# A change to a kernel

A Trainium2 kernel in raw Bass. Each change is traced through the code before it is run; then its result is given, and at the end why.

## The inputs

From the reference program:

~~~python
D_MODEL = 1024
BATCH = 1
SEQ = 1024
DEPTH = 1
GRID_W = 64
CTX_LEN = 256
N_MOD = 6
DIFF_HEADS = 4
DIFF_DH = 64
DIFF_VD = 2 * DIFF_DH
ATTN_WIDTH = DIFF_HEADS * DIFF_VD
HY_WIDTH = D_MODEL - ATTN_WIDTH
HY_ORDER = 2
HY_DIRS = 2
HY_EMB_DIM = 33
HY_BANDS = (HY_EMB_DIM - 1) // 2
HY_FILTER_ORDER = 64
HY_DECAY_TARGET = 1e-2
HY_FAST_DECAY_PCT = 0.3
HY_SLOW_DECAY_PCT = 1.5
Q_COLS = DIFF_HEADS * 2 * DIFF_DH
K_COLS = Q_COLS
V_COLS = ATTN_WIDTH
HY_COLS = (HY_ORDER + 1) * HY_WIDTH
IN_COLS = Q_COLS + K_COLS + V_COLS + HY_COLS
MIX_WIDTH = ATTN_WIDTH + HY_WIDTH
D_FF = 2816
SHORT_CONV = 3
ROPE_BASE = 10000.0
QBLOCK = 128
EPS = 1e-6
F32 = jnp.float32
CHUNK = 64
LEFT_CHUNKS = 8
HEAD_DIM = 64
N_HEADS_A = 8
N_HEADS_B = 8
WIDTH_A = N_HEADS_A * HEAD_DIM
WIDTH_B = N_HEADS_B * HEAD_DIM
MAX_REL = 128
N_REL = 2 * MAX_REL + 1
QUERY_BLOCK = 128
CONV_WIDTH = 3
IN_WIDTH = 3 * WIDTH_A + 3 * WIDTH_B + 2 * D_MODEL
_drawn_inputs = setup_inputs
def setup_inputs(seed=0):
    out = dict(first_inputs(seed))
    for name, value in second_inputs(seed + 1).items():
        if name != "x":
            out[name + "_2"] = value
    return out
def setup_inputs(seed=0):
    import zlib
    import numpy as np
    out = dict(_drawn_inputs(seed))
    spreads = {}
    factors = {'b_mod': 3.11,
     'norm_mix': 8.0,
     'norm_ffn': 8.0,
     'lam_q1': 8.0,
     'lam_k1': 8.0,
     'lam_q2': 5.138,
     'lam_k2': 22.221,
     'subln': 8.0,
     'hy_conv_b': 5.324,
     'hy_freq': 8.0,
     'hy_norm': 8.0,
     'ffn_conv_b': 8.0,
     'norm1_g_2': 5.795,
     'q_norm_g_2': 8.0,
     'k_norm_g_2': 8.0,
     'rel_bias_2': 6.343,
     'norm2_g_2': 3.804,
     'ffn_conv_b_2': 7.855}
    for name, (base, spread) in spreads.items():
        noise = np.random.default_rng([zlib.crc32(name.encode()), seed]).standard_normal(out[name].shape)
        drawn = base * np.exp(spread * noise) if base else spread * noise
        out[name] = __import__('jax').numpy.asarray(drawn.astype(out[name].dtype))
    for name, factor in factors.items():
        out[name] = (out[name] * factor).astype(out[name].dtype)
    return out
~~~

## The kernel

This version passes the check below. Parts that the changes do not touch are left out, as marked.

~~~python
from contextlib import ExitStack
import math
import numpy as np
import concourse.bass as bass
from concourse import mybir
F32 = mybir.dt.float32
F32R = mybir.dt.float32r
ALU = mybir.AluOpType
ACT = mybir.ActivationFunctionType
AX = mybir.AxisListType
DFF = 2816
NF = DFF // 128
NH_F = NF // 2
EPS = 1e-6
# ... lines 15 to 62 left out
    def mark(self, *key):
        self.count += self.by
        assert self.final or key not in self.value, key
        assert not self.final or self.value[key] == self.count, key
        self.value[key] = self.count
        return self.sem, self.by
    def at(self, *key):
        assert not self.final or key in self.value, key
        return self.sem, self.value.get(key, self.by)
# ... lines 72 to 76 left out
    def then_inc(self, *a):
        return self
# ... lines 79 to 85 left out
    def wait_ge(self, sem, value):
        if self.seen.get(id(sem), 0) < value:
            self.seen[id(sem)] = value
            self.x.wait_ge(sem, value)
# ... lines 90 to 102 left out
        self.reciprocal, self.memset = x.reciprocal, x.memset
# ... lines 104 to 111 left out
class Stage:
# ... lines 113 to 115 left out
    def every(self):
        return [s for s in (self.pe, self.act, self.dve, self.pool) if s.final]
def after(e, *signals):
    for s in signals:
        e.wait_ge(*s.last())
# ... lines 121 to 167 left out
def blk(i, n=128):
    return slice(i * n, (i + 1) * n)
def pairs_start():
    order = [("mlp", i) for i in range(3)]
# ... lines 172 to 178 left out
def pe_start(k, e):
    s, PS, H = k.start, k.PS, k.H
    P = k.pairs_start
    free = {b: [] for b in range(8)}
    def claim(b):
        for x in free[b]:
            e.wait_ge(*x)
# ... lines 186 to 197 left out
        free[b] = [s.dve.at("arg", i, 0)]
# ... lines 199 to 248 left out
def act_start(k, e):
    s, PS, H = k.start, k.PS, k.H
    P = k.pairs_start
# ... lines 252 to 317 left out
def dve_start(k, e):
    s, PS, H = k.start, k.PS, k.H
    P = k.pairs_start
# ... lines 321 to 327 left out
    lamb = k.lamb
    e.wait_ge(*s.act.at("lam"))
    e.tensor_tensor(lamb[:, 2:3], lamb[:, 1:2], lamb[:, 0:1], ALU.subtract).then_inc(*s.dve.mark("lam", 0))
    e.wait_ge(*s.dve.at("lam", 0))
    e.tensor_scalar(lamb[:, 3:4], lamb[:, 2:3], LAM_INIT, None, ALU.subtract).then_inc(*s.dve.mark("lam", 1))
# ... lines 333 to 455 left out
def slots_qkv():
    order = [("v", i) for i in range(4)] + [("vc",)]
# ... lines 458 to 463 left out
def pairs_qkv():
    order = []
# ... lines 466 to 473 left out
    before = k.slots_qkv[key][1]
# ... lines 475 to 480 left out
def pe_qkv(k, e, free):
    s, PS, H, Hc = k.qkv, k.PS, k.H, k.Hc
    P = k.pairs_qkv
    def claim(b):
        for x in free[b]:
            e.wait_ge(*x)
# ... lines 487 to 501 left out
    free[6] = [k.start.act.at("lam")]
    free[7] = [k.start.dve.at("modc")]
# ... lines 504 to 528 left out
    free[0], free[1] = [s.dve.at("vc")], [s.act.at("vc")]
    def rope(n):
        sl = k.slots_qkv["rope", n, 0][0]
# ... lines 532 to 545 left out
        free[b] = free[b + 1] = [s.act.at("rope", n)]
# ... lines 547 to 567 left out
        free[b] = free[b + 1] = [s.dve.at("hy", n, 1)]
# ... lines 569 to 573 left out
    free[7] = [s.dve.at("modx")]
    return free
def act_qkv(k, e):
    s, PS, H, Hc = k.qkv, k.PS, k.H, k.Hc
    P = k.pairs_qkv
    after(e, *k.start.every())
    for i in range(8):
        for h in range(2):
            e.wait_ge(*s.dve.at("x", i, h))
            e.activation(H[:, 0, i, blk(h, 512)], k.X[:, i, blk(h, 512)], ACT.Identity, bias=k.modx[:, i:i + 1]).then_inc(*s.act.mark("x_hi", i, h))
    after(e, *k.st_ko)
    for i in range(8):
        e.wait_ge(*s.dve.at("c", i))
        e.activation(Hc[:, 0, i, :], k.xc[:, i, :], ACT.Identity, bias=k.modc[:, i:i + 1]).then_inc(*s.act.mark("c_hi", i))
# ... lines 588 to 593 left out
    for i in range(0, 8, 2):
        sl = k.slots_qkv["v", i // 2][0]
        e.activation(k.ev[:, sl, 512:1024], PS[:, i + 1, :], ACT.Copy).then_inc(*s.act.mark("v", i))
# ... lines 597 to 600 left out
    e.activation(k.ev[:, k.slots_qkv["vc",][0], 512:1024], PS[:, 1, :], ACT.Copy).then_inc(*s.act.mark("vc"))
    for n in range(8):
        split_high(k, e, unit + 3)
        unit += 1
# ... lines 605 to 611 stand in the diff
    for n in range(12):
        split_high(k, e, unit + 3)
        unit += 1
        ev_free(k, e, ("hy", n))
        e.wait_ge(*s.pe.at("hy", n))
        o = k.ev[:, k.slots_qkv["hy", n][0], :]
        e.activation(o, k.two(P["hy", n]), ACT.Identity, bias=k.small[:, cb + n:cb + n + 1], scale=k.small[:, cw + 12 + n:cw + 13 + n]).then_inc(*s.act.mark("hy", n))
# ... lines 619 to 621 left out
def dve_qkv(k, e):
    s, PS, H, Hc = k.qkv, k.PS, k.H, k.Hc
    P = k.pairs_qkv
    after(e, *k.start.every())
    def x_low(i, h):
        e.wait_ge(*s.act.at("x_hi", i, h))
        e.scalar_tensor_tensor(H[:, 1, i, blk(h, 512)], k.X[:, i, blk(h, 512)], k.modx[:, i:i + 1], H[:, 0, i, blk(h, 512)].bitcast(F32),
                               ALU.add, ALU.subtract).then_inc(*s.dve.mark("x_lo", i, h))
    def c_low(i):
        e.wait_ge(*s.act.at("c_hi", i))
        e.scalar_tensor_tensor(Hc[:, 1, i, :], k.xc[:, i, :], k.modc[:, i:i + 1], Hc[:, 0, i, :].bitcast(F32),
                               ALU.add, ALU.subtract).then_inc(*s.dve.mark("c_lo", i))
    for n in range(17):
        if n < 16:
            i, h = n // 2, n % 2
            x = k.X[:, i, blk(h, 512)]
            e.scalar_tensor_tensor(x, x, k.gsc[:, i:i + 1], k.Rx[:, blk(h, 512)], ALU.mult, ALU.mult).then_inc(*s.dve.mark("x", i, h))
# ... lines 639 to 652 left out
    for i in range(0, 8, 2):
        sl = k.slots_qkv["v", i // 2][0]
        e.tensor_copy(k.ev[:, sl, 0:512], PS[:, i, :]).then_inc(*s.dve.mark("v", i))
# ... lines 656 to 677 left out
    e.tensor_copy(k.ev[:, k.slots_qkv["vc",][0], 0:512], PS[:, 0, :]).then_inc(*s.dve.mark("vc"))
    def rope(n):
# ... lines 680 to 682 left out
        for h in range(2):
            sl = blk(h, 512)
            e.wait_ge(*s.pe.at("rope", n, h))
            e.tensor_tensor(k.ev[:, a, sl], PS[:, 6, :], k.rope[:, 1, sl], ALU.mult).then_inc(*s.dve.mark("rsin", n, h))
        e.wait_ge(*s.dve.at("rsin", n, 1))
        e.tensor_tensor(k.ev[:, a, :], k.ev[:, a, :], k.ev[:, b, :], ALU.add).then_inc(*s.dve.mark("radd", n))
    for n in range(8):
# ... lines 690 to 693 left out
        if n >= 4:
            sl = k.slots_qkv["kc", n][0]
            ev_free(k, e, ("kc", n))
            e.wait_ge(*s.pe.at("kc", n))
            e.tensor_copy(k.ev[:, sl, 0:256], PS[:, P["kc", n], 0:256]).then_inc(*s.dve.mark("kc", n))
# ... lines 699 to 703 left out
    for n in range(12):
# ... lines 705 to 707 left out
        w0, w2 = k.small[:, cw + n:cw + n + 1], k.small[:, cw + 24 + n:cw + 25 + n]
        e.wait_ge(*s.act.at("hy", n))
        e.scalar_tensor_tensor(o[:, 1:1024], p[:, 0:1023], w0, o[:, 1:1024], ALU.mult, ALU.add).then_inc(*s.dve.mark("hy", n, 0))
# ... lines 711 to 721 left out
    e.tensor_tensor(k.modx[:, 16:48], k.mv[:, 0, 16:48], k.small[:, b0 + 16:b0 + 48], ALU.add).then_inc(*s.dve.mark("modx"))
    e.wait_ge(*s.dve.at("modx"))
    e.scalar_tensor_tensor(k.gsc[:, 16:24], k.modx[:, 32:40], 1.0, k.small[:, nf:nf + 8], ALU.add, ALU.mult).then_inc(*s.dve.mark("g_ffn"))
# ... lines 725 to 735 stand in the diff
        sl = k.slots_qkv[key][0]
        before = k.slots_qkv[key][1]
        if before and not (before[0] == "rope" and before[2] == 1):
            e.wait_ge(*k.st_ev[sl].at(*before))
        e.dma_start(dst, src).then_inc(*k.st_ev[sl].mark(*key))
# ... lines 741 to 750 stand in the diff
        e.wait_ge(*s.act.at("v", i))
        store(("v", i // 2), k.d_v[2 + i:4 + i].rearrange("t p n -> p t n"), k.ev[:, sl, :].rearrange("p (t n) -> p t n", t=2))
    e.wait_ge(*s.dve.at("vc"))
    e.wait_ge(*s.act.at("vc"))
    store(("vc",), k.d_v[0:2].rearrange("t p n -> p t n"), k.ev[:, k.slots_qkv["vc",][0], :].rearrange("p (t n) -> p t n", t=2))
    def rope(n):
        a, b = k.slots_qkv["rope", n, 0][0], k.slots_qkv["rope", n, 1][0]
        e.wait_ge(*k.in_rope.last())
        e.wait_ge(*s.act.at("rope", n))
        ev_free(k, e, ("rope", n, 1))
        e.tensor_tensor(k.ev[:, b, :], k.ev[:, a, :], k.rope[:, 0, :], ALU.mult).then_inc(*s.pool.mark("rcos", n))
# ... lines 762 to 773 left out
    for n in range(8):
        e.wait_ge(*k.st_ev[k.slots_qkv["rope", n, 0][0]].at("rope", n, 0))
# ... lines 776 to 779 left out
    for n in range(12):
        e.wait_ge(*s.dve.at("hy", n, 1))
        store(("hy", n), k.d_hy[n], k.ev[:, k.slots_qkv["hy", n][0], :])
def sp_qkv(k, e):
    load_weights(k, e, 37)
    after(e, *k.start.every(), *k.st_ko)
    e.dma_start(k.xc, k.A["ctxT"].rearrange("k p n -> p k n")).then_inc(*k.in_ctx.mark(1))
# ... lines 787 to 864 stand in the diff
        e.wait_ge(*k.st_ev[k.slots_qkv["hy", n][0]].at("hy", n))
# ... lines 866 to 964 stand in the diff
        for x in free[b]:
            e.wait_ge(*x)
    for o in range(2):
        for c in range(4):
# ... lines 969 to 973 left out
            x.then_inc(*s.pe.mark("turn", o, c))
# ... lines 975 to 988 left out
        for ft in range(8):
            j, uh, ul = take(k, e, "dinv", ft)
            e.wait_ge(*s.dve.at("q_lo", o, ft))
            for c in range(4):
# ... lines 993 to 997 left out
                if ft == 7:
                    x.then_inc(*s.pe.mark("inv", o, c))
# ... lines 1000 to 1007 left out
def act_hyena(k, e):
    s, PS, H, QR = k.hyena, k.PS, k.H, k.QR
    after(e, *k.att1.every())
    unit = k.unit_hyena
    for o in range(2):
        for b in range(8):
            pm, st = b // 4, b % 4
            if o:
                e.wait_ge(*s.pe.at("inv", 0, 3))
            e.wait_ge(*s.pe.at("turn", o, 3))
            e.activation(H[:, 0, 4 + st, blk(pm, 512)], PS[:, b, :], ACT.Copy).then_inc(*s.act.mark("p_hi", o, b))
# ... lines 1019 to 1042 left out
def dve_hyena(k, e):
    s, PS, H, QR = k.hyena, k.PS, k.H, k.QR
# ... lines 1045 to 1047 left out
    for o in range(2):
# ... lines 1049 to 1062 left out
        for b in range(8):
            pm, st = b // 4, b % 4
# ... lines 1065 to 1124 left out
                e.tensor_scalar(r, PS[:, 6 + c // 2, :], 1.0 / 512, EPS, ALU.mult, ALU.add).then_inc(*s.dve.mark("norm", c // 2))
# ... lines 1126 to 1135 left out
def pool_hyena(k, e):
    s, QR = k.hyena, k.QR
    z, tp, kt, H = k.z, k.tp, k.kt, k.H
# ... lines 1139 to 1149 left out
    for o in range(2):
        for c in range(3):
# ... lines 1152 to 1155 left out
            if c >= 2:
                e.wait_ge(*s.pe.at("turn", o, c - 2))
# ... lines 1158 to 1160 left out
            e.tensor_tensor(tp[:, c % 2, 512:1024], z[:, c, 0:512], z[:, c, 1023:511:-1], ALU.subtract).then_inc(*s.pool.mark("minus", o, c))
        load_k(o, 0)
        for ft in range(8):
# ... lines 1164 to 1171 left out
            e.tensor_tensor(c_, c_, ki, ALU.subtract).then_inc(*s.pool.mark("q", o, ft, 1))
# ... lines 1173 to 1183 left out
    for h in range(2):
        for c in (1, 3):
            e.wait_ge(*s.act.at("hi", h, c))
            e.wait_ge(*s.dve.at("out", h, c))
            e.tensor_tensor(H[:, 1, 4 + c, blk(h, 512)], z[:, c, blk(h, 512)], H[:, 0, 4 + c, blk(h, 512)].bitcast(F32),
                            ALU.subtract).then_inc(*s.pool.mark("lo", h, c))
def sp_hyena(k, e):
    load_weights(k, e, k.unit_hyena + 3)
# ... lines 1192 to 1198 stand in the diff
    def __init__(self, s, units, x_src, gate, tmp, R, acc, X, tok, begun, first, gcol, shcol, first_pair):
        self.s, self.units, self.x_src, self.gate = s, units, x_src, gate
        self.tmp, self.R, self.acc, self.X = tmp, R, acc, X
# ... lines 1202 to 1204 left out
def pe_out(k, e, O, free):
    s, PS, H = O.s, k.PS, k.H
    def claim(b):
        for x in free[b]:
            e.wait_ge(*x)
# ... lines 1210 to 1224 left out
    if O.begun:
        for h in range(2):
            claim(6 + h)
            e.wait_ge(*k.hyena.dve.at("sum", 3))
            e.matmul(PS[:, 6 + h, :], k.ones[:, :], k.tp[:, 0, blk(h, 512)], start=True, stop=True).then_inc(*s.pe.mark("hy_norm", h))
# ... lines 1230 to 1244 left out
    for h in range(2):
        claim(h)
        e.wait_ge(*s.dve.at("acc7", h))
        e.matmul(PS[:, h, :], k.ones[:, :], O.acc[:, blk(h, 512)], start=True, stop=True).then_inc(*s.pe.mark("norm", h))
        free[h] = [s.dve.at("norm", h)]
# ... lines 1250 to 1265 left out
    s, PS = O.s, k.PS
# ... lines 1267 to 1306 left out
    s, H = O.s, k.H
# ... lines 1308 to 1326 left out
    s, H, PS = O.s, k.H, k.PS
# ... lines 1328 to 1342 left out
            e.tensor_scalar(r, PS[:, g, :], 1.0 / 1024, EPS, ALU.mult, ALU.add).then_inc(*s.dve.mark("norm", g))
# ... lines 1344 to 1354 left out
    s, H = O.s, k.H
# ... lines 1356 to 1363 left out
class Ffn:
    def __init__(self, s, up, down, second, gate, X, hid, cv, hs, acc, O, first):
        self.s, self.up, self.down, self.second, self.gate = s, up, down, second, gate
        self.X, self.hid, self.cv, self.hs, self.acc, self.O, self.first = X, hid, cv, hs, acc, O, first
# ... lines 1368 to 1372 left out
    def order(self, fh):
        return [(2 * ((1 + 22 * (fh + 1)) % 4) + q) % 8 for q in range(8)]
def pe_ffn(k, e, F, free):
    s, PS, H = F.s, k.PS, k.H
    def claim(b):
        for x in free[b]:
            e.wait_ge(*x)
# ... lines 1380 to 1391 left out
        free[b] = free[b + 1] = [s.dve.at("conv", f, 1) if ab == 0 or F.second else s.dve.at("hid", fh, i)]
# ... lines 1393 to 1427 left out
    s, PS = F.s, k.PS
# ... lines 1429 to 1434 left out
        e.activation(to, k.two(F.pair(fh, i, ab)), ACT.Identity, bias=k.small[:, cb + f:cb + f + 1], scale=w).then_inc(*s.act.mark("conv", f))
# ... lines 1436 to 1488 left out
    s, PS = F.s, k.PS
# ... lines 1490 to 1580 left out
    s, f, PS = k.mid, F.s, k.PS
    b = mid_banks(F)
    def claim(b):
        for x in free[b]:
            e.wait_ge(*x)
# ... lines 1586 to 1593 left out
    free[b[0]], free[b[1]], free[b[2]] = [s.dve.at("m1", 0)], [s.dve.at("g", 0)], [s.dve.at("m1", 1)]
    free[F.order(1)[0]] = [s.dve.at("g", 1)]
    return free
def act_mid(k, e, F):
    s, H = k.mid, k.H
# ... lines 1599 to 1612 left out
    s, f, H, PS = k.mid, F.s, k.H, k.PS
# ... lines 1614 to 1629 left out
            e.tensor_scalar(r, PS[:, bx, :], EPS / 1024, EPS * EPS, ALU.mult, ALU.add).then_inc(*s.dve.mark("eps", g))
# ... lines 1631 to 1650 left out
    s, H = k.mid, k.H
# ... lines 1652 to 1667 left out
def slots_proj2():
    order = [("v", vs, i) for vs in range(2) for i in range(4)]
    for n in range(8):
        order += [("n", n), ("n2", n)]
    order += [("p", n) for n in range(8, 32)]
    return {key: (i % 6, order[i - 6] if i >= 6 else None) for i, key in enumerate(order)}
def ev2_free(k, e, key):
    before = k.slots_proj2[key][1]
# ... lines 1676 to 1681 left out
def pe_proj2(k, e, free):
    s, PS, H = k.proj2, k.PS, k.H
    def claim(b):
        for x in free[b]:
            e.wait_ge(*x)
# ... lines 1687 to 1700 left out
    def square_sums(n):
        sl = k.slots_proj2["n2", n][0]
# ... lines 1703 to 1718 left out
        free[b] = free[b + 1] = [s.act.at("p", n)]
# ... lines 1720 to 1722 left out
def act_proj2(k, e):
    s, PS = k.proj2, k.PS
# ... lines 1725 to 1734 left out
    for n in range(32):
# ... lines 1736 to 1746 left out
        key = ("n", n) if n < 8 else ("p", n)
# ... lines 1748 to 1750 left out
    s, PS = k.proj2, k.PS
# ... lines 1752 to 1781 left out
    at = k.in_pair[s]
# ... lines 1783 to 1786 left out
def pool_proj2(k, e):
    s = k.proj2
    def store(key, dst, src):
        sl, before = k.slots_proj2[key]
# ... lines 1791 to 1808 left out
    for n in range(8, 32):
        if n == 16:
# ... lines 1811 to 1813 left out
            for m in range(16):
                key = ("n", m) if m < 8 else ("p", m)
# ... lines 1816 to 1824 left out
NS = 5
# ... lines 1826 to 1831 left out
def turns_att2():
    out, n = {}, 0
    for j, (br, h, t) in enumerate(JOBS):
        for c in range(0, span(br, t)[1] // 128, 4):
            out[j, c] = (4 + n % 2, "dve" if br == 0 and (n + 1) % 3 == 0 else "act")
            n += 1
    return out
# ... lines 1839 to 1863 left out
def pe_att2(k, e, free):
    s, PS = k.att2, k.PS
    def claim(b):
        for x in free[b]:
            e.wait_ge(*x)
    def scores(j):
        br, h, t = JOBS[j]
        lo, n = span(br, t)
        b, pn = 2 * (j % 2), 4 * br + h // 2
        e.wait_ge(*k.in_pair[pn % 2].at(pn, 3))
        e.wait_ge(*k.proj2.pool.at("zero", 1))
        for a in range(0, n, 512):
            w = min(512, n - a)
            claim(b + a // 512)
            x = e.matmul(PS[:, b + a // 512, 0:w], k.q2[:, pn % 2, h % 2, blk(t)], k.k2[:, pn % 2, lo * 128 + a:lo * 128 + a + w], start=True, stop=True)
        free[b] = free[b + 1] = [s.dve.at("biased", j) if br == 0 else s.act.at("take", j)]
        x.then_inc(*s.pe.mark("s", j))
    def turn(j):
        br, h, t = JOBS[j]
        lo, n = span(br, t)
        src = k.E2[:, j % NS, :] if br == 0 else k.Sc[:, j % NS, :]
        e.wait_ge(*s.dve.at("w", j))
        for c in chunks_att2(j):
            m = min(4, n // 128 - c)
            b = k.turns_att2[j, c][0]
            claim(b)
            for q in range(m):
                x = e.transpose(PS[:, b, blk(q)], src[:, blk(c + q)], k.ident[:, :])
            x.then_inc(*s.pe.mark("turn", j, c))
            free[b] = [turned(k, j, c)]
    def values_of(j):
        br, h, t = JOBS[j]
        gr, p, r0 = t // 4, h // 2, 64 * (h % 2)
        pn, ob = 4 * br + p, 6 + t // 4
        for i in range(j - 3, j + 1):
            for c in chunks_att2(i):
                e.wait_ge(*turned(k, i, c))
        claim(ob)
        kbs = list(range(4 * gr + 4))
        if gr == 1 and br == 0:
            kbs = [4, 0, 1, 2, 3, 5, 6, 7]
        for kb in kbs:
            i0, i1 = max(0, kb - 4 * gr), min(3, kb + 4 - 4 * gr) if br == 0 else 3
            cols = slice(i0 * 128, (i1 + 1) * 128)
            x = e.matmul(PS[r0:r0 + 64, ob, cols], k.v2[:, pn % 2, kb, r0:r0 + 64], k.WT2[:, kb, cols], start=(kb == kbs[0]), stop=(kb == kbs[-1]),
                         skip_group_check=True)
        x.then_inc(*s.pe.mark("pv", j))
        if h % 2:
            free[ob] = [s.dve.at("o_lo", j)]
# ... lines 1913 to 1920 left out
def act_att2(k, e):
    s, PS, H = k.att2, k.PS, k.H
    st, E, Sc = k.st2, k.E2, k.Sc
    after(e, *k.proj2.every(), *k.st_ev)
    def exponents(j):
        br, h, t = JOBS[j]
        n = span(br, t)[1]
        if br == 0:
            ev = E[:, j % NS, 0:n]
            e.wait_ge(*s.dve.at("max", j))
            e.activation(ev, ev, ACT.Exp, bias=st[:, j % NS, 1:2], accum_out=st[:, j % NS, 2:3]).then_inc(*s.act.mark("exp", j))
            return
        p = k.two(2 * (j % 2))[:, 0:n]
        if j >= NS:
            for c in chunks_att2(j - NS):
                e.wait_ge(*s.pe.at("turn", j - NS, c))
        e.wait_ge(*s.dve.at("ones"))
        e.wait_ge(*s.pe.at("s", j))
        e.activation(E[:, j % NS, 1024 - n:1024], p, ACT.Sigmoid, scale=-0.125).then_inc(*s.act.mark("keep", j))
        e.wait_ge(*s.dve.at("biased", NJ // 2 - 1))
        e.activation(Sc[:, j % NS, 0:n], p, ACT.Sigmoid, scale=0.125).then_inc(*s.act.mark("take", j))
    def turn(j):
        br, h, t = JOBS[j]
        lo, n = span(br, t)
        for c in chunks_att2(j):
            b, eng = k.turns_att2[j, c]
            if eng != "act":
                continue
            m = min(4, n // 128 - c)
            if j >= 4:
                e.wait_ge(*s.pe.at("pv", j // 4 * 4 - 1))
            e.wait_ge(*s.pe.at("turn", j, c))
            e.activation(k.WT2[:, lo + c:lo + c + m, blk(t % 4)], PS[:, b, 0:m * 128].rearrange("p (k n) -> p k n", k=m), ACT.Copy).then_inc(*s.act.mark("turn", j, c))
    def leave(j):
        br, h, t = JOBS[j]
        if h % 2 == 0:
            return
        gr = t // 4
        e.wait_ge(*s.pe.at("pv", j))
        e.activation(H[:, 0, 4 * br + h // 2, blk(gr, 512)], PS[:, 6 + gr, :], ACT.Copy).then_inc(*s.act.mark("o_hi", j))
# ... lines 1961 to 1967 left out
def dve_att2(k, e):
    s, PS, H = k.att2, k.PS, k.H
    st, E, Sc, B = k.st2, k.E2, k.Sc, k.B
    after(e, *k.proj2.every(), *k.st_ev)
    e.memset(E[:, :, 1024:1025], 1.0).then_inc(*s.dve.mark("ones"))
    def biased(j):
# ... lines 1974 to 1977 left out
        ev = E[:, j % NS, 0:n]
# ... lines 1979 to 1985 left out
        e.tensor_reduce(st[:, j % NS, 0:1], ev, AX.X, ALU.max).then_inc(*s.dve.mark("max_raw", j))
        e.wait_ge(*s.dve.at("max_raw", j))
        e.tensor_scalar(st[:, j % NS, 1:2], st[:, j % NS, 0:1], -1.0, None, ALU.mult).then_inc(*s.dve.mark("max", j))
    def finish(j):
        br, h, t = JOBS[j]
        n = span(br, t)[1]
        if br == 0:
            ev = E[:, j % NS, 0:n]
# ... lines 1994 to 2004 left out
    def turn(j):
        br, h, t = JOBS[j]
        lo, n = span(br, t)
        for c in chunks_att2(j):
            b, eng = k.turns_att2[j, c]
            if eng != "dve":
                continue
            m = min(4, n // 128 - c)
            if j >= 4:
                e.wait_ge(*s.pe.at("pv", j // 4 * 4 - 1))
            e.wait_ge(*s.pe.at("turn", j, c))
            e.tensor_copy(k.WT2[:, lo + c:lo + c + m, blk(t % 4)], PS[:, b, 0:m * 128].rearrange("p (k n) -> p k n", k=m)).then_inc(*s.dve.mark("turn", j, c))
    def leave(j):
        br, h, t = JOBS[j]
        if h % 2 == 0:
            return
        gr = t // 4
        e.wait_ge(*s.act.at("o_hi", j))
        e.tensor_tensor(H[:, 1, 4 * br + h // 2, blk(gr, 512)], PS[:, 6 + gr, :], H[:, 0, 4 * br + h // 2, blk(gr, 512)].bitcast(F32),
                        ALU.subtract).then_inc(*s.dve.mark("o_lo", j))
# ... lines 2025 to 2033 left out
def pool_att2(k, e):
    s, E, Sc = k.att2, k.E2, k.Sc
# ... lines 2036 to 2050 left out
    s, PS, H = k.branch, k.PS, k.H
    def claim(b):
        for x in free[b]:
            e.wait_ge(*x)
# ... lines 2055 to 2069 left out
    s, H = k.branch, k.H
# ... lines 2071 to 2077 left out
def dve_branch(k, e):
    s, H = k.branch, k.H
# ... lines 2080 to 2084 left out
    for n in range(8):
        split_low(k, e, k.unit_branch + n + 2)
        sl = 2 * (n % 2)
# ... lines 2088 to 2095 left out
def pool_branch(k, e):
    s, H = k.branch, k.H
    after(e, *k.att2.every(), *k.st_ev)
    def load(n):
        for br in range(2):
            sl = 2 * (n % 2) + br
# ... lines 2102 to 2115 left out
    free = pe_start(k, e)
    free = pe_qkv(k, e, free)
    free = pe_att1(k, e, free)
    free = pe_hyena(k, e, free)
    free = pe_out(k, e, k.O1, free)
    free = pe_ffn(k, e, k.F1, free)
    free = pe_mid(k, e, k.F1, free)
    free = pe_proj2(k, e, free)
    free = pe_att2(k, e, free)
    free = pe_branch(k, e, free)
    free = pe_out(k, e, k.O2, free)
# ... lines 2127 to 2191 left out
def build(nc, A, OUT):
    with ExitStack() as ctx:
# ... lines 2194 to 2197 left out
        k.start, k.qkv, k.att1, k.hyena = Stage(sem, "start"), Stage(sem, "qkv"), Stage(sem, "att1"), Stage(sem, "hyena")
# ... lines 2199 to 2201 left out
        k.high, k.low = Signal(sem("weights_high")), Signal(sem("weights_low"))
        landed = []
        def dma(name):
            landed.append(Signal(sem(name), 16))
# ... lines 2206 to 2212 left out
        k.in_head = [dma(f"in_head{i}") for i in range(2)]
# ... lines 2214 to 2219 left out
        k.nothing = (k.low.sem, 1)
# ... lines 2221 to 2226 left out
        k.H = keep("H", [128, 2, 8, 1024], F32R)
# ... lines 2228 to 2230 left out
        k.ident, k.ones = keep("ident", [128, 128]), keep("ones", [128, 128])
        k.modx, k.modc, k.gsc = keep("modx", [128, 48]), keep("modc", [128, 16]), keep("gsc", [128, 40])
        k.lamb, k.csl, k.sg, k.lt = keep("lamb", [128, 8]), keep("csl", [128, 8, 2]), keep("sgc", [128, 16]), keep("lt", [64, 2])
        rest = place[0]
        def stage(at, *tensors):
            out = []
            for name, shape, dt in tensors:
                out.append(nc.alloc_sbuf_tensor_at(name, shape, dt, offset=rest + at))
                at += -(-4 * math.prod(shape[1:]) // 32) * 32
            assert rest + at <= nc.sbuf_usable_end, (name, rest + at)
            return out
        k.X, k.Rx, k.Rc = stage(0, ("Xp", [128, 8, 1024], F32), ("Rx", [128, 1024], F32), ("Rc", [128, 256], F32))
        k.w4, k.dl, k.zf, k.w1, k.w23, k.fcol, k.h3, k.win, k.hw, k.eo, k.ks, k.ko = stage(
            37888, ("w4", [128, 2048], F32), ("dl", [128, 2048], F32), ("zf", [33, 1024], F32), ("w1", [33, 64], F32),
            ("w23", [128, 256], F32), ("fcol", [128, 16], F32), ("h3", [128, 512], F32), ("win", [128, 2, 1024], F32),
            ("hw", [128, 2, 1024], F32), ("eo", [128, 2, 1024], F32), ("ks", [128, 2, 512], F32), ("ko", [128, 4, 512], F32))
        k.mlp_arg, k.mlp_turn = k.win[:, 0, 0:512], k.win[:, 1, 0:512]
# ... lines 2248 to 2262 stand in the diff
            X, acc = stage(0, (f"X{n}", [128, 8, 1024], F32), (f"acc{n}", [128, 1024], F32))
            tmp, R = stage(36864, (f"tmp{n}", [128, 2, 1024], F32), (f"R{n}", [128, 1024], F32))
            hid, cv, hs = stage(36864, (f"hid{n}", [128, NH_F, 1024], F32), (f"cv{n}", [128, 2, 1024], F32), (f"hs{n}", [128, 3, 2, 512], F32R))
            return X, acc, tmp, R, hid, cv, hs
        k.q2, k.k2, k.v2, k.B = stage(0, ("q2", [128, 2, 2, 1024], F32), ("k2", [128, 2, 1024], F32), ("v2", [128, 2, 8, 128], F32), ("B2", [128, 8, 640], F32))
        k.ev2, k.Rk, k.bones = stage(53248, ("ev2", [128, 6, 1024], F32), ("Rk", [128, 2, 1024], F32), ("bones", [128, 128], F32))
# ... lines 2269 to 2271 left out
        k.PS = ctx.enter_context(nc.psum_tensor("PS", [128, 8, 512], F32))
        k.mv = k.PS[:, 7, 0:96].rearrange("p (j c) -> p c j", c=2)
        def two(b):
            return k.PS[:, b:b + 2, :].rearrange("p a n -> p (a n)")
# ... lines 2276 to 2279 left out
        k.two, k.sm = two, sm
        k.d_K, k.d_q, k.d_k = scr("scr_K", [16, 128, 1024]), scr("scr_q", [4, 128, 1024]), scr("scr_k", [4, 128, 1280])
        k.d_v, k.d_hy, k.d_x = scr("scr_v", [10, 128, 512]), scr("scr_hy", [12, 128, 1024]), scr("scr_x", [8, 128, 1024])
        k.d_qk2, k.d_v2, k.d_g = scr("scr_qk2", [16, 128, 1024]), scr("scr_v2", [2, 8, 128, 512]), scr("scr_g", [16, 128, 1024])
        k.sched = schedule()
        k.split = [j for j, (name, _) in enumerate(k.sched) if name not in WHOLE]
        k.order = {j: m for m, j in enumerate(k.split)}
        names = [name for name, _ in k.sched]
# ... lines 2288 to 2297 stand in the diff
        X, acc, tmp, R, hid, cv, hs = residual(1)
        k.O1 = Out(k.out1, "wout", A["xT"], lambda n: k.modx[:, 16 + n:17 + n], tmp, R, acc, X, at_qkv, 3, names.index("wout"),
                   lambda i: k.gsc[:, 16 + i:17 + i], lambda i: k.modx[:, 24 + i:25 + i], 0)
        k.F1 = Ffn(k.ffn1, "up", "down", False, lambda n: k.modx[:, 40 + n:41 + n], X, hid, cv, hs, acc, k.O1, names.index("up"))
        X, acc, tmp, R, hid, cv, hs = residual(2)
# ... lines 2303 to 2317 left out
def constants():
# ... lines 2319 to 2325 left out
    inv = (f32(10000.0) ** (-np.arange(16, dtype=f32) / f32(16))).astype(f32)
    tok = np.arange(1024)
    row, col = (tok // 64).astype(f32), (tok % 64).astype(f32)
    rope = np.zeros((128, 2, 1024), f32)
# ... lines 2330 to 2335 left out
        rope[p, 0] = np.cos(ang)
        sgn = -1.0 if d % 32 < 16 else 1.0
        rope[p, 1] = sgn * np.sin(ang)
# ... lines 2339 to 2373 left out
        for st in range(4):
# ... lines 2375 to 2439 left out
~~~

## The check

Each version is built for the chip and then run in the instruction-level simulator with its race detector on. The run must end, and the outputs must be finite and agree with the reference within bounds. A version can fail by a data race, a semaphore race, a deadlock, NaN or inf, wrong values, a read of memory that it has not written, or a refusal by the build. The simulator fills memory that was never written with NaN and refuses most reads of bytes that still belong to an earlier tile.

## Change 1, to the kernel above

~~~diff
--- before.py
+++ after.py
@@ -605,7 +605,7 @@
         sl = k.slots_qkv["rope", n, 0][0]
         ev_free(k, e, ("rope", n, 0))
         e.wait_ge(*s.pe.at("qk", n))
-        e.activation(k.ev[:, sl, :], k.two(P["qk", n]), ACT.Copy).then_inc(*s.act.mark("rope", n))
+        e.activation(k.ev[:, sl, :], k.two(P["qk", n]), ACT.Copy, scale=0.125 if n < 4 else 1.0).then_inc(*s.act.mark("rope", n))
         split_high(k, e, unit + 3)
         unit += 1
     cb, cw = SOFF["hy_conv_b"], SOFF["hy_conv_w"]
@@ -725,11 +725,10 @@
 def load_head(k, e, h):
     s = h % 2
     if h >= 2:
-        e.wait_ge(*k.att1.pe.at("pv", h - 2, 1))
-    e.dma_start(k.q1[0:64, s, 0, :], k.d_q[h][0:64]).then_inc(*k.in_head[s].mark(h, 0))
-    e.dma_start(k.q1[64:128, s, 1, :], k.d_q[h][64:128]).then_inc(*k.in_head[s].mark(h, 1))
-    e.dma_start(k.k1[:, s, :], k.d_k[h]).then_inc(*k.in_head[s].mark(h, 2))
-    e.dma_start(k.v1[:, s], k.d_v[:, :, blk(h)].rearrange("t p n -> p t n")).then_inc(*k.in_head[s].mark(h, 3))
+        e.wait_ge(*k.att1.pe.at("pv", 4 * (h - 2) + 3))
+    e.dma_start(k.q1[:, s, :], k.d_q[h]).then_inc(*k.in_head[s].mark(h, 0))
+    e.dma_start(k.k1[:, s, :], k.d_k[h]).then_inc(*k.in_head[s].mark(h, 1))
+    e.dma_start(k.v1[:, s], k.d_v[:, :, blk(h)].rearrange("t p n -> p t n")).then_inc(*k.in_head[s].mark(h, 2))
 def pool_qkv(k, e):
     s = k.qkv
     def store(key, dst, src):
@@ -741,10 +740,6 @@
     after(e, *k.start.every())
     after(e, *k.st_ko)
     e.wait_ge(*s.dve.at("c_lo", 7))
-    e.memset(k.q1[64:128, :, 0, :], 0.0).then_inc(*s.pool.mark("zero", 0))
-    e.wait_ge(*s.pool.at("zero", 0))
-    e.memset(k.q1[0:64, :, 1, :], 0.0).then_inc(*s.pool.mark("zero", 1))
-    e.wait_ge(*s.pool.at("zero", 1))
     for i in range(0, 8, 2):
         sl = k.slots_qkv["v", i // 2][0]
         e.wait_ge(*s.dve.at("v", i))
@@ -787,78 +782,80 @@
     e.dma_start(k.rope[:, :, :], k.A["rope"][:, :, :]).then_inc(*k.in_rope.mark(0))
     e.dma_start(k.perm[:, :], k.A["perm"][:, :]).then_inc(*k.in_rope.mark(1))
 CHUNKS = [(0, 512), (512, 1024), (1024, 1280)]
-def banks_att1():
-    order = []
-    for j in range(36):
-        if j % 4 == 1 and j > 4:
-            order.append(("pv", j - 2))
-        if 0 < j < 33:
-            order += [("turn", j - 1, c) for c in range(3)]
-        if j % 4 == 2 and j > 4:
-            order.append(("norm", j - 3))
-    return {key: 6 + i % 2 for i, key in enumerate(order)}
 def wide(k, m):
     return k.PS[:, 3 * m:3 * m + 3, :].rearrange("p a n -> p (a n)")[:, 0:1280]
+def pair_at(j, n):
+    g, odd = divmod(j - 2 - n, 2)
+    return g if not odd and 0 <= g < 16 else None
 def pe_att1(k, e, free):
     s, PS = k.att1, k.PS
-    BK = k.banks_att1
     def claim(b):
         for x in free[b]:
             e.wait_ge(*x)
-    def scores(j, m):
+    def scores(j):
         h, t = j // 8, j % 8
-        e.wait_ge(*k.in_head[h % 2].at(h, 3))
-        e.wait_ge(*k.qkv.pool.at("zero", 1))
+        e.wait_ge(*k.in_head[h % 2].at(h, 2))
         for c, (a, b) in enumerate(CHUNKS):
-            claim(3 * m + c)
-            x = e.matmul(PS[:, 3 * m + c, 0:b - a], k.q1[:, h % 2, m, blk(t)], k.k1[:, h % 2, a:b], start=True, stop=True)
-            free[3 * m + c] = [s.act.at("exp", j, m)]
-        x.then_inc(*s.pe.mark("s", j, m))
+            for m in range(2):
+                claim(3 * m + c)
+                r = slice(64 * m, 64 * m + 64)
+                x = e.matmul(PS[:, 3 * m + c, 0:b - a], k.q1[r, h % 2, blk(t)], k.k1[r, h % 2, a:b], start=True, stop=True)
+                free[3 * m + c] = [s.act.at("exp", j, m)]
+                if c == 2:
+                    x.then_inc(*s.pe.mark("s", j, m))
     def turn(j, c):
-        b = BK["turn", j, c]
-        claim(b)
-        e.wait_ge(*s.dve.at("wt", j))
+        claim(6)
+        e.wait_ge(*s.dve.at("w", j))
         n = 4 if c < 2 else 2
         for q in range(n):
-            x = e.transpose(PS[:, b, blk(q)], k.Wt1[:, j % 2, blk(4 * c + q)], k.ident[:, :])
+            x = e.transpose(PS[:, 6, blk(q)], k.E1[:, j % 2, 0, blk(4 * c + q)], k.ident[:, :])
         x.then_inc(*s.pe.mark("turn", j, c))
-        free[b] = [s.act.at("turn", j, c)]
-    def values_of(j):
-        h, t = j // 8, j % 8
-        b = BK["pv", j]
-        claim(b)
-        for c in range(3):
-            e.wait_ge(*s.act.at("turn", j, c))
-        for kb in range(10):
-            x = e.matmul(PS[:, b, :], k.v1[:, h % 2, kb, :], k.WT1[:, kb, :], start=(kb == 0), stop=(kb == 9))
-        x.then_inc(*s.pe.mark("pv", h, t // 4))
-        free[b] = [s.act.at("o", j)]
-    def norm_of(j):
-        b = BK["norm", j]
-        claim(b)
-        e.wait_ge(*s.act.at("sq", j))
-        e.matmul(PS[:, b, :], k.ones[:, :], k.sq1[:, (j // 4) % 2, :], start=True, stop=True).then_inc(*s.pe.mark("norm", j))
-        free[b] = [s.dve.at("norm", j)]
-    scores(0, 0)
-    scores(0, 1)
-    for j in range(36):
+        free[6] = [(s.dve if c else s.act).at("turn", j, c)]
+    def values_of(g, kbs):
+        if kbs[0] == 0:
+            claim(7)
+        for j in (2 * g, 2 * g + 1):
+            for c in range(3):
+                e.wait_ge(*(s.dve if c else s.act).at("turn", j, c))
+        for kb in kbs:
+            x = e.matmul(PS[:, 7, 0:256], k.v1[:, g // 4 % 2, kb, :], k.WT1[:, g % 2, kb, :], start=(kb == 0), stop=(kb == 9))
+        if kbs[-1] == 9:
+            x.then_inc(*s.pe.mark("pv", g))
+            free[7] = [s.act.at("sq", g)]
+    def norms(g):
+        claim(7)
+        if g < 16:
+            for t in range(2):
+                x = e.matmul(PS[:, 7, 256 + t:257 + t], k.sq1[:, g % 2, blk(t)], k.ones[:, 0:1], start=True, stop=True)
+            x.then_inc(*s.pe.mark("ss", g))
+            free[7] = [s.act.at("ss", g)]
+        if g:
+            e.wait_ge(*s.pool.at("r", g - 1))
+            for t in range(2):
+                i = 2 * (g - 1) + t
+                x = e.matmul(PS[:, 7, blk(t)], k.fac1[:, 1, i:i + 1].to_broadcast([128, 128]), k.ident[:, :], start=True, stop=True)
+            x.then_inc(*s.pe.mark("r", g - 1))
+            free[7] = [s.act.at("r", g - 1)]
+    scores(0)
+    for j in range(37):
         if j + 1 < 32:
-            scores(j + 1, 0)
-        if j % 4 == 1 and j > 4:
-            values_of(j - 2)
-        if 0 < j < 33:
-            turn(j - 1, 0)
-        if j + 1 < 32:
-            scores(j + 1, 1)
-        if 0 < j < 33:
-            turn(j - 1, 1)
-            turn(j - 1, 2)
-        if j % 4 == 2 and j > 4:
-            norm_of(j - 3)
+            scores(j + 1)
+        if j < 32:
+            turn(j, 0)
+        if j >= 4 and j % 2 == 0:
+            norms((j - 4) // 2)
+        g = (j - 2) // 2
+        if 2 <= j < 34 and j % 2:
+            values_of(g, [5, 6, 7])
+        if j < 32:
+            turn(j, 1)
+        if 2 <= j < 34:
+            values_of(g, [8, 9] if j % 2 else [0, 1, 2, 3, 4])
+        if j < 32:
+            turn(j, 2)
     return free
 def act_att1(k, e):
     s, PS, H = k.att1, k.PS, k.H
-    BK = k.banks_att1
     st, E, O, sq = k.st1, k.E1, k.O1t, k.sq1
     after(e, *k.qkv.every())
     for n in range(6, 12):
@@ -866,99 +863,115 @@
     def exponents(j, m):
         sj = j % 2
         if j >= 2:
-            e.wait_ge(*s.dve.at("wt", j - 2))
+            e.wait_ge(*(s.pe.at("turn", j - 2, 2) if m == 0 else s.dve.at("w", j - 2)))
         e.wait_ge(*s.dve.at("max", j, m))
-        e.activation(E[:, sj, m, :], wide(k, m), ACT.Exp, bias=st[:, sj, 2 + m:3 + m], scale=0.125,
-                     accum_out=st[:, sj, 4 + m:5 + m]).then_inc(*s.act.mark("exp", j, m))
-    def turn(j, c):
-        n = 4 if c < 2 else 2
-        if j >= 4:
-            g = j // 4 - 1
-            e.wait_ge(*s.pe.at("pv", g // 2, g % 2))
-        e.wait_ge(*s.pe.at("turn", j, c))
-        e.activation(k.WT1[:, 4 * c:4 * c + n, blk(j % 4)], PS[:, BK["turn", j, c], 0:n * 128].rearrange("p (k n) -> p k n", k=n),
-                     ACT.Copy).then_inc(*s.act.mark("turn", j, c))
-    def leave(j):
-        g = j // 4
-        e.wait_ge(*s.pe.at("pv", g // 2, g % 2))
+        sums = k.fac1[:, 2, j:j + 1] if m == 0 else st[:, sj, 2:3]
+        e.activation(E[:, sj, m, :], wide(k, m), ACT.Exp, bias=st[:, sj, m:m + 1], accum_out=sums).then_inc(*s.act.mark("exp", j, m))
+    def turn(j):
+        g = j // 2
         if g >= 2:
-            e.wait_ge(*s.dve.at("o_lo", j - 8))
-        e.activation(O[:, g % 2, :], PS[:, BK["pv", j], :], ACT.Copy).then_inc(*s.act.mark("o", j))
-        e.wait_ge(*s.act.at("o", j))
-        e.activation(sq[:, g % 2, :], O[:, g % 2, :], ACT.Square).then_inc(*s.act.mark("sq", j))
+            e.wait_ge(*s.pe.at("pv", g - 2))
+        e.wait_ge(*s.pe.at("turn", j, 0))
+        e.activation(k.WT1[:, g % 2, 0:4, blk(j % 2)], PS[:, 6, :].rearrange("p (k n) -> p k n", k=4), ACT.Copy).then_inc(*s.act.mark("turn", j, 0))
+    def leave(g):
+        p = PS[:, 7, 0:256]
+        e.wait_ge(*s.pe.at("pv", g))
+        if g >= 4:
+            e.wait_ge(*s.pool.at("o_lo", g - 4))
+        e.activation(O[:, g % 4, :], p, ACT.Copy).then_inc(*s.act.mark("o", g))
+        if g >= 2:
+            e.wait_ge(*s.pe.at("ss", g - 2))
+        e.activation(sq[:, g % 2, :], p, ACT.Square).then_inc(*s.act.mark("sq", g))
+    def norms(g):
+        if g < 16:
+            e.wait_ge(*s.pe.at("ss", g))
+            e.activation(k.fac1[:, 0, blk(g, 2)], PS[:, 7, 256:258], ACT.Copy).then_inc(*s.act.mark("ss", g))
+        if g:
+            if g >= 3:
+                e.wait_ge(*s.pool.at("o", g - 3))
+            e.wait_ge(*s.pe.at("r", g - 1))
+            e.activation(k.Rb1[:, (g - 1) % 2, :], PS[:, 7, 0:256], ACT.Copy, scale=k.lamb[:, 4:5]).then_inc(*s.act.mark("r", g - 1))
+    def high(g):
+        e.wait_ge(*s.pool.at("o", g))
+        e.activation(H[:, 0, g // 4, blk(g % 4, 256)], O[:, g % 4, :], ACT.Copy).then_inc(*s.act.mark("o_hi", g))
     for m in range(2):
         exponents(0, m)
-    for j in range(36):
-        if 0 < j < 33:
-            turn(j - 1, 0)
+    for j in range(38):
+        if pair_at(j, 5) is not None:
+            high(pair_at(j, 5))
+        if pair_at(j, 2) is not None:
+            leave(pair_at(j, 2))
+        if j < 32:
+            turn(j)
+        if 4 <= j < 38 and j % 2 == 0:
+            norms((j - 4) // 2)
         if j + 1 < 32:
-            exponents(j + 1, 0)
-        if j % 4 == 1 and j > 4:
-            leave(j - 2)
-        if 0 < j < 33:
-            turn(j - 1, 1)
-            turn(j - 1, 2)
-        if j + 1 < 32:
-            exponents(j + 1, 1)
-        if j % 4 == 2 and j > 4:
-            x = sq[:, ((j - 3) // 4) % 2, :]
-            e.wait_ge(*s.dve.at("norm", j - 3))
-            e.activation(x, x, ACT.Sqrt).then_inc(*s.act.mark("norm", j - 3))
-        if j % 4 == 3 and j > 4:
-            g = (j - 4) // 4
-            e.wait_ge(*s.dve.at("o", j - 4))
-            e.activation(H[:, 0, g // 2, blk(g % 2, 512)], O[:, g % 2, :], ACT.Copy).then_inc(*s.act.mark("o_hi", j - 4))
+            for m in range(2):
+                exponents(j + 1, m)
 def dve_att1(k, e):
-    s, PS, H = k.att1, k.PS, k.H
-    BK = k.banks_att1
-    st, E, O, sq, Wt = k.st1, k.E1, k.O1t, k.sq1, k.Wt1
+    s, PS = k.att1, k.PS
+    st, E, fac = k.st1, k.E1, k.fac1
     after(e, *k.qkv.every())
     for n in range(6, 12):
         e.wait_ge(*k.st_ev[k.slots_qkv["hy", n][0]].at("hy", n))
     def most(j, m):
-        sj = j % 2
         e.wait_ge(*s.pe.at("s", j, m))
-        e.tensor_reduce(st[:, sj, m:m + 1], wide(k, m), AX.X, ALU.max).then_inc(*s.dve.mark("max_raw", j, m))
-        e.wait_ge(*s.dve.at("max_raw", j, m))
-        e.tensor_scalar(st[:, sj, 2 + m:3 + m], st[:, sj, m:m + 1], -0.125, None, ALU.mult).then_inc(*s.dve.mark("max", j, m))
+        if j >= 2:
+            e.wait_ge(*s.act.at("exp", j - 2, m))
+        e.tensor_reduce(st[:, j % 2, m:m + 1], wide(k, m), AX.X, ALU.max, negate=True).then_inc(*s.dve.mark("max", j, m))
     def combine(j):
         sj = j % 2
-        for m in range(2):
-            e.wait_ge(*s.act.at("exp", j, m))
-        e.reciprocal(st[:, sj, 6:8], st[:, sj, 4:6]).then_inc(*s.dve.mark("inv", j))
+        e.wait_ge(*s.act.at("exp", j, 0))
+        e.wait_ge(*s.act.at("exp", j, 1))
+        e.reciprocal(st[:, sj, 3:4], st[:, sj, 2:3]).then_inc(*s.dve.mark("inv", j))
         e.wait_ge(*s.dve.at("inv", j))
-        e.tensor_tensor(st[:, sj, 8:9], st[:, sj, 7:8], k.lamb[:, 3:4], ALU.mult).then_inc(*s.dve.mark("lam", j))
-        if j >= 2:
-            e.wait_ge(*s.pe.at("turn", j - 2, 2))
-        e.tensor_scalar(Wt[:, sj, :], E[:, sj, 0, :], st[:, sj, 6:7], None, ALU.mult).then_inc(*s.dve.mark("w0", j))
-        e.wait_ge(*s.dve.at("w0", j))
-        e.scalar_tensor_tensor(Wt[:, sj, :], E[:, sj, 1, :], st[:, sj, 8:9], Wt[:, sj, :], ALU.mult, ALU.add).then_inc(*s.dve.mark("wt", j))
+        e.scalar_tensor_tensor(st[:, sj, 4:5], fac[:, 2, j:j + 1], st[:, sj, 3:4], k.lamb[:, 3:4], ALU.mult, ALU.mult).then_inc(*s.dve.mark("lam", j))
+        e.wait_ge(*s.dve.at("lam", j))
+        e.scalar_tensor_tensor(E[:, sj, 0, :], E[:, sj, 1, :], st[:, sj, 4:5], E[:, sj, 0, :], ALU.mult, ALU.add).then_inc(*s.dve.mark("w", j))
+    def turn(j, c):
+        g = j // 2
+        if g >= 2:
+            e.wait_ge(*s.pe.at("pv", g - 2))
+        n = 4 if c < 2 else 2
+        e.wait_ge(*s.pe.at("turn", j, c))
+        e.tensor_copy(k.WT1[:, g % 2, 4 * c:4 * c + n, blk(j % 2)], PS[:, 6, 0:128 * n].rearrange("p (k n) -> p k n", k=n)).then_inc(*s.dve.mark("turn", j, c))
+    def squares_of(g):
+        at = blk(g, 2)
+        e.scalar_tensor_tensor(fac[:, 3, at], fac[:, 2, at], EPS, fac[:, 2, at], ALU.mult, ALU.mult).then_inc(*s.dve.mark("eps", g))
+        e.wait_ge(*s.dve.at("eps", g))
+        e.wait_ge(*s.act.at("ss", g))
+        e.scalar_tensor_tensor(fac[:, 3, at], fac[:, 0, at], 1.0 / 128, fac[:, 3, at], ALU.mult, ALU.add).then_inc(*s.dve.mark("ss", g))
     for m in range(2):
         most(0, m)
     for j in range(36):
-        if j + 1 < 32:
-            most(j + 1, 0)
         if j < 32:
             combine(j)
         if j + 1 < 32:
-            most(j + 1, 1)
-        if j % 4 == 2 and j > 4:
-            x = sq[:, ((j - 3) // 4) % 2, :]
-            e.wait_ge(*s.pe.at("norm", j - 3))
-            e.tensor_scalar(x, PS[:, BK["norm", j - 3], :], 1.0 / 128, EPS, ALU.mult, ALU.add).then_inc(*s.dve.mark("norm", j - 3))
-        if j % 4 == 3 and j > 4:
-            g = (j - 4) // 4
-            x, o = sq[:, g % 2, :], O[:, g % 2, :]
-            e.wait_ge(*s.act.at("norm", j - 4))
-            e.reciprocal(x, x).then_inc(*s.dve.mark("norm_inv", j - 4))
-            e.wait_ge(*s.dve.at("norm_inv", j - 4))
-            e.scalar_tensor_tensor(o, o, k.lamb[:, 4:5], x, ALU.mult, ALU.mult).then_inc(*s.dve.mark("o", j - 4))
-            e.wait_ge(*s.act.at("o_hi", j - 4))
-            e.tensor_tensor(H[:, 1, g // 2, blk(g % 2, 512)], o, H[:, 0, g // 2, blk(g % 2, 512)].bitcast(F32),
-                            ALU.subtract).then_inc(*s.dve.mark("o_lo", j - 4))
+            for m in range(2):
+                most(j + 1, m)
+        if j < 32:
+            turn(j, 1)
+            turn(j, 2)
+        if pair_at(j, 2) is not None:
+            squares_of(pair_at(j, 2))
 def pool_att1(k, e):
-    for h in range(2, 4):
-        load_head(k, e, h)
+    s, fac, O, H = k.att1, k.fac1, k.O1t, k.H
+    after(e, *k.qkv.every())
+    e.memset(k.power1[:, :], -0.5).then_inc(*s.pool.mark("power"))
+    e.wait_ge(*s.pool.at("power"))
+    for g in range(17):
+        if g and g % 4 == 0 and g < 12:
+            load_head(k, e, g // 4 + 1)
+        if g < 16:
+            at = blk(g, 2)
+            e.wait_ge(*s.dve.at("ss", g))
+            e.tensor_tensor(fac[:, 1, at], fac[:, 3, at], k.power1[:, :], ALU.pow).then_inc(*s.pool.mark("r", g))
+        if g:
+            o, at = O[:, (g - 1) % 4, :], blk((g - 1) % 4, 256)
+            e.wait_ge(*s.act.at("r", g - 1))
+            e.tensor_tensor(o, o, k.Rb1[:, (g - 1) % 2, :], ALU.mult).then_inc(*s.pool.mark("o", g - 1))
+            e.wait_ge(*s.act.at("o_hi", g - 1))
+            e.tensor_tensor(H[:, 1, (g - 1) // 4, at], o, H[:, 0, (g - 1) // 4, at].bitcast(F32), ALU.subtract).then_inc(*s.pool.mark("o_lo", g - 1))
 def pe_hyena(k, e, free):
     s, PS, H, QR = k.hyena, k.PS, k.H, k.QR
     def claim(b):
@@ -1192,7 +1205,7 @@
     for n in range(4):
         e.wait_ge(*k.st_ev[k.slots_qkv["hy", n][0]].at("hy", n))
     after(e, *k.qkv.every())
-    e.wait_ge(*k.att1.dve.at("wt", 31))
+    e.wait_ge(*k.att1.pe.at("turn", 31, 2))
     for c in range(4):
         e.dma_start(k.z[:, c, :], k.d_hy[c]).then_inc(*k.in_z[c].mark(0))
 class Out:
@@ -2248,15 +2261,14 @@
         k.mlp_out = [k.h3[:, :], k.hw[:, 0, 0:512], k.h3[:, :]]
         k.xc0 = k.ko[:, :, :].rearrange("p a n -> p (a n)").rearrange("p (k n) -> p k n", k=8)
         k.q1, k.k1, k.v1, k.Hc, k.rope, k.perm = stage(
-            37888, ("q1", [128, 2, 2, 1024], F32), ("k1", [128, 2, 1280], F32), ("v1", [128, 2, 10, 128], F32),
+            37888, ("q1", [128, 2, 1024], F32), ("k1", [128, 2, 1280], F32), ("v1", [128, 2, 10, 128], F32),
             ("Hc", [128, 2, 8, 256], F32R), ("rope", [128, 2, 1024], F32), ("perm", [128, 128], F32))
         k.xc = k.k1[:, :, :].rearrange("p a n -> p (a n)")[:, 0:2048].rearrange("p (k n) -> p k n", k=8)
         k.ev, k.macc = k.X[:, 0:6], [k.X[:, 6], k.X[:, 7]]
-        k.E1, k.sq1, k.st1 = stage(74752, ("E1", [128, 2, 2, 1280], F32), ("sq1", [128, 2, 512], F32), ("st1", [128, 2, 12], F32))
-        xf = k.X[:, :, :].rearrange("p k n -> p (k n)")
-        k.WT1 = xf[:, 0:5120].rearrange("p (k n) -> p k n", k=10)
-        k.Wt1 = xf[:, 5120:7680].rearrange("p (s n) -> p s n", s=2)
-        k.O1t = k.Rx[:, :].rearrange("p (s n) -> p s n", s=2)
+        k.E1, k.sq1, k.Rb1, k.st1, k.fac1, k.power1 = stage(
+            74752, ("E1", [128, 2, 2, 1280], F32), ("sq1", [128, 2, 256], F32), ("Rb1", [128, 2, 256], F32), ("st1", [128, 2, 8], F32),
+            ("fac1", [128, 4, 32], F32), ("power1", [128, 2], F32))
+        k.WT1, k.O1t = stage(0, ("WT1", [128, 2, 10, 256], F32), ("O1t", [128, 4, 256], F32))
         k.QR, k.tp = stage(0, ("QR", [128, 2, 8, 1024], F32R), ("tp", [128, 2, 1024], F32))
         k.z, k.kt = stage(74752, ("z", [128, 4, 1024], F32), ("kt", [128, 2, 1024], F32))
         def residual(n):
@@ -2288,10 +2300,10 @@
         k.first_rest = [j for j, name in enumerate(names) if name == "wmodr"]
         k.unit_hyena, k.unit_proj2, k.unit_branch = names.index("dfwd"), names.index("proj2"), names.index("br")
         k.pairs_start, k.pairs_qkv, k.slots_qkv = pairs_start(), pairs_qkv(), slots_qkv()
-        k.banks_att1, k.slots_proj2, k.turns_att2 = banks_att1(), slots_proj2(), turns_att2()
+        k.slots_proj2, k.turns_att2 = slots_proj2(), turns_att2()
         def at_qkv(q, h):
             if q < 4:
-                return [k.att1.dve.at("o_lo", 8 * q + 4 * h + 3)]
+                return [k.att1.pool.at("o_lo", 4 * q + 2 * h + 1)]
             return [k.hyena.pool.at("lo", h, q - 4) if q % 2 else k.hyena.dve.at("lo", h, q - 4)]
         def at_branch(q, h):
             return [k.branch.pool.at("lo", q) if q % 3 == 2 else k.branch.dve.at("lo", q)]
~~~

### Trace

1. Hunks in order.
   - act_qkv: `scale=0.125 if n < 4` on the q copies.
   - load_head: three DMAs, waiting on `pv` of pair 4(h-2)+3. The zero memsets of q1 go.
   - pe_att1: scores as two 64-row matmuls into banks 0-2 and 3-5, turns in bank 6, pv/ss/r in bank 7.
   - act_att1, dve_att1, pool_att1: the norm is spread over `fac1`, `Rb1`, `O1t` and `sq1`.
   - sp_hyena: the z load waits on `turn 31,2`.
   - build: q1 halves, WT1/O1t go to offset 0, new Rb1/fac1/power1.
   - at_qkv: waits on pool `o_lo`.

2. Scaling. d_q has 4 entries and `kc` starts at n = 4, so n < 4 is q. rcos reads the scaled ev, and PE can only read the SBUF copy, so both rope terms carry 0.125. The exp drops its scale and its bias is the negated max. Consistent.

3. Head loads. Slot h%2 gets three marks, so `at(h, 2)` is 48, then 96 for h+2. Head 2 waits for pv 3, the last pair of head 0; the scores of head 0 precede it on PE. Is q1 read without zeros? Scores use `r` of 64 rows on both operands, all DMA-written. Closed.

4. Places. q1 37888-46080, k1 to 56320, v1 to 66560, Hc to 82944, rope to 91136, perm to 91648. xc lies on k1, and pool waits for `c_lo` 7 in pool_qkv. E1 74752-95232, sq1 to 97280, Rb1 to 99328, st1 to 99392, fac1 to 99904, power1 to 99936. The residual stage already reaches 36864+81920+... beyond rest+139000, so space holds. WT1 0-20480 and O1t to 24576 lie on the six ev slots. Do ev stores still read them? ACT and DVE wait on hy stores 6..11, one per slot. Closed.

5. E1 and st1. exp(j,0) waits for turn(j-2,2), the last reader of E[sj,0]; exp(j,1) waits for w(j-2). max(j,m) waits for exp(j-2,m), the reader of its bias. w(j) waits for both exps. `st[2]` is rewritten only after w(j-2). Closed.

6. Bank 6. turn(j,0) claims DVE turn(j-1,2); turn(j,1) claims ACT turn(j,0); turn(j,2) claims DVE turn(j,1). Writers and readers alternate. WT1 slot g%2 waits for pv g-2 on both engines. Closed.

7. Arithmetic. w = E0 + E1·(sum0/sum1)·lamb3, so O is sum0 times the old value. EPS·sum0² plus meanO², to the power -0.5, cancels sum0. The r matmul with broadcast weights and ident gives r by column on every partition, 2(g-1)+t matching column blk(t); lamb4 scales per partition. sum0 is at least 1, since the maximum is included. Values agree.

8. Bank 7 accumulation. pv of g takes kb 0-4 at j = 2g+2, 5-7 and 8-9 at j = 2g+3; norms run at even j before kb 0-4. At j = 4: norms(0), then pv 1 begins; at j = 5 it ends; at j = 6 norms(1). No start falls inside an open group. Closed.

9. Deadlock. At j = 2g+4 ACT does leave(g), turn, norms(g). PE norms(g) needs sq g, and r(g-1) from pool, which needs DVE ss(g-1) at j = 2g+2 and o_hi(g-3) at j = 2g+1. High(g) at j = 2g+7 needs pool o(g), which needs ACT r(g) at j = 2g+6. Last trips: norms(16) at j = 36, high(15) at j = 37, pool g = 16 ends with o_lo 15. Head 2 is loaded in pool iteration 4, after o_hi 2 at j = 11, and is needed at j = 15. No cycle.

10. Bank 7 readers in norms, middle trip g = 1 (j = 6). PE: `claim(7)` waits for sq 1. The ss matmuls write columns 256-257 and mark ss 1; `free[7] = [s.act.at("ss", g)]` is set. Then `if g:` follows with only `e.wait_ge(*s.pool.at("r", g - 1))` and matmuls into 0:256 of the same bank. ACT meanwhile waits for pe ss 1 and runs `e.activation(k.fac1[:, 0, blk(g, 2)], PS[:, 7, 256:258], ACT.Copy)`. Does pool r 0 imply that this read is done? Pool r 0 waits for DVE ss 0, which waits for ACT ss 0, issued one pair earlier. Nothing in the chain names ACT ss 1. No claim stands between: the list just set is overwritten by `act r` unread.

11. Is pool r(g-1) late enough to separate them in practice? DVE ss 0 comes at j = 4, and pool's loop has nothing else to wait for before r 0. It is normally ready by j = 6, so PE goes straight from ss 1 into the r 0 matmuls while ACT, released by ss 1, reads bank 7. The same holds for g = 1..15. The Trainium skill's PSUM page says that a TensorE write and a ScalarE read of one bank and quadrant at once collide even at disjoint columns; both accesses here span all four quadrants. By bytes the columns are disjoint, and the next write of 256:258 is behind ACT r, which follows ss on the in-order ACT queue. The fault is only at bank level.

12. Other bank 7 edges: pv to leave (pe pv), leave to norms (sq), r to next pv (act r), end of stage act r 15. All ordered. Banks 0-5: both row tiles write separate banks, and DVE max precedes ACT exp in each. Closed.

13. Hyena edges. z covers 74752-91136, inside E1; turn 31,2 is the last E1 reader and follows w 31. kt lies on sq1 and Rb1; its waits are in omitted lines. at_qkv: o_lo 4q+2h+1 covers both 256-column blocks of a half. Closed.

14. Operands. Copy with a per-partition scale and pow on pool have no printed obstacle. Weighing: values, places and waits close; the one open ordering is PE r(g-1) against ACT ss(g) in bank 7, repeated for 15 pairs. The forecast is a PSUM bank conflict reported as a race, with doubt whether disjoint columns are counted.

Verdict before the run: it fails with a data race (chance of passing: 42 in 100).

### Result

The version failed with a data race.

~~~text
PsumBankConflict: PSUM bank conflict (core 0): Activation READ(PS) and the earlier PE WRITE(PS) both use PSUM bank 7, partitions 0-31, and nothing orders them: the earlier instruction is PE instruction #2034 and engine Activation is only synchronized with PE instructions through #2032.
Prior Instruction I-2373 :  PE Matmult out=[dt.float32@PS_set+3712:[[4096, 128], [1, 128]]] in=[dt.float32@ident_53_set:[[128, 128], [1, 128]], dt.float32@fac1_87_set+33:[[128, 128], [0, 128]]] start_tensor_calc=True stop_tensor_calc=True tile_size=(128, 128) tile_position=(0, 0)  update:S[att1_sums]++1
Current Instruction I-20150 : ACT Activation wait:S[att1_sums]>=39 out=[dt.float32@fac1_87_set+2:[[128, 128], [1, 2]]] in=[dt.float32@PS_set+3840:[[4096, 128], [1, 2]], 0, 1, 0] func=ActivationFunctionType.Copy  update:S[att1_act_out]++1
~~~

## Trying a fix

Step 10 found it. PE instruction #2034 is the second `r` matmul of g = 1 (PS+3712 is bank 7, column 128; fac1+33 is i = 1); the Activation read at PS+3840 is `ss` 1, ordered only through #2032, the last `ss` matmul. The repair tried here makes the `r` matmuls wait for ACT `ss` g.

~~~diff
--- before.py
+++ after.py
@@ -831,4 +831,5 @@
             free[7] = [s.act.at("ss", g)]
         if g:
+            claim(7)
             e.wait_ge(*s.pool.at("r", g - 1))
             for t in range(2):
~~~

For g = 1 to 15 the new `claim(7)` reads the list just set to ACT `ss` g, so the `r` matmuls follow that read; at g = 16 it repeats the first claim. ACT needs only PE `ss` g for that read and waits for PE `r` afterwards, so no cycle arises. No count or space changes. What remains is a fault later in the run, in left-out hyena lines or in the values, hidden by this early stop. Chance of passing: 85 in 100.

The patched version passed the check.

The run confirms that the added `claim(7)` removes the conflict and that no second fault was hidden behind it; the patched version was not run on a chip. The patch cures the fault. It gives up only the overlap of the `r` matmuls with ACT's read of `ss` in the same bank, which the rule forbids. No other printed bank 7 group needs the same mend.

## Why change 1 failed

The rule that decides the case is in the Trainium skill's PSUM page: ordering goes by bank and quadrant, not by address. That page measures a TensorE write against a ScalarE read at disjoint columns as a `PSUM_COLLISION` with status 1004 and mostly wrong reads, so a chip is exposed too when the two coincide (not run). Before the change, `turn`, `values_of` and `norm_of` each called `claim(b)` ahead of their own matmul group.

The trace in hindsight. Step 10 decided it: the list set after `ss` is overwritten unread. Step 11 carried it to bank level, and the result settles the doubt left in step 14: disjoint columns are counted. The pass of the patched version agrees with the steps that found no cycle and no other open edge in bank 7.

Step 4 is false in "36864+81920... beyond rest+139000": `hid`, `cv` and `hs` take 45056 + 8192 + 12288 = 65536, ending at 102400. That still exceeds 99936, so space holds.

Step 13 is incomplete in "kt lies on sq1 and Rb1": `kt` spans 91136 to 99328, so it also covers the last 4096 bytes of `E1`. Its waits rested on left-out lines. The recount of 15 pairs holds, g = 1 to 15.

To carry over. When two matmul groups in one PSUM bank and the same partition quadrants get separate marks, check that the second group waits for the reader that the first mark releases; disjoint columns do not separate them, and a free list reassigned before any claim orders nothing.
